# A change to a kernel

A Trainium2 kernel in Tile for eight cores. Each change is traced through the code before it is run; then its result is given, and at the end why.

## The inputs

From the reference program:

~~~python
D_MODEL = 1024
BATCH = 1
SEQ = 512
DEPTH = 2
DEC_BATCH = 1
DEC_SEQ = 512
PAST_LEN = 128
GRID_W = 64
QBLK = 128
N_MEM = 256
EPS = 1e-6
ROPE_THETA = 10000.0
A_HEADS = 8
A_KV_HEADS = 2
A_GROUP = A_HEADS // A_KV_HEADS
A_DIM = 64
B_HEADS = 4
B_DIM = 64
B_VDIM = 2 * B_DIM
A_Q = A_HEADS * A_DIM
A_KV = A_KV_HEADS * A_DIM
B_QK = B_HEADS * 2 * B_DIM
B_V = B_HEADS * B_VDIM
EVEN_IN = A_Q + 2 * A_KV + 2 * B_QK + B_V
EVEN_MIX = A_HEADS * A_DIM + B_HEADS * B_VDIM
C_HEADS = 16
C_Q_RANK = 384
C_KV_RANK = 256
C_NOPE = 64
C_ROPE = 32
C_VDIM = 64
ODD_IN = C_Q_RANK + C_KV_RANK + C_ROPE
C_MIX = C_HEADS * C_VDIM
X_HEADS = 4
X_DIM = D_MODEL // X_HEADS
D_FF = ((-(-8 * D_MODEL // 3) + 255) // 256) * 256
N_EVEN = (DEPTH + 1) // 2
N_ODD = DEPTH // 2
kernel_name = 'hybrid_gqa_diff_mla_encoder'
~~~

The reference program's inputs, by name, type and shape, before any split over the cores:

~~~text
x_prompt: bfloat16 [1, 512, 1024]
x_sample: bfloat16 [1, 512, 1024]
mem_prompt: bfloat16 [1, 256, 1024]
mem_sample: bfloat16 [1, 256, 1024]
norm_mix: bfloat16 [2, 1024]
e_w_in: bfloat16 [1, 1024, 2304]
e_q_norm: bfloat16 [1, 64]
e_k_norm: bfloat16 [1, 64]
e_lam_q1: bfloat16 [1, 64]
e_lam_k1: bfloat16 [1, 64]
e_lam_q2: bfloat16 [1, 64]
e_lam_k2: bfloat16 [1, 64]
e_subln: bfloat16 [1, 128]
e_w_out: bfloat16 [1, 1024, 1024]
o_w_in: bfloat16 [1, 1024, 672]
o_q_norm: bfloat16 [1, 384]
o_kv_norm: bfloat16 [1, 256]
o_w_uq: bfloat16 [1, 384, 1536]
o_w_ukv: bfloat16 [1, 256, 2048]
o_w_out: bfloat16 [1, 1024, 1024]
norm_cross: bfloat16 [2, 1024]
norm_mem: bfloat16 [2, 1024]
w_cq: bfloat16 [2, 1024, 1024]
w_ckv: bfloat16 [2, 1024, 2048]
w_co: bfloat16 [2, 1024, 1024]
norm_ffn: bfloat16 [2, 1024]
w_gu: bfloat16 [2, 1024, 5632]
w_down: bfloat16 [2, 2816, 1024]
final_norm: bfloat16 [1024]
~~~

## The kernel

This version passes the check below. Parts that the changes do not touch are left out, as marked.

~~~python
import contextlib
import functools
import math
import numpy as np
from concourse import mybir, bass
from concourse.masks import make_identity
from concourse.libnrt import (
    TRN2_NUM_CORES_PER_NODE as NODE,
    PhysicalAddress,
    get_dma_mask_from_physical,
    logical_to_physical_core_id,
)
BF = mybir.dt.bfloat16
F16 = mybir.dt.float16
F32 = mybir.dt.float32
AL = mybir.AluOpType
AF = mybir.ActivationFunctionType
AX = mybir.AxisListType
EPS = 1e-6
def input_shard_spec():
    return {
        "o_w_uq": (None, None, ("core_b", "hbm")),
        "o_w_ukv": (None, None, ("core_b", "hbm")),
        "w_down": (None, "hbm", None),
    }
# ... lines 26 to 45 left out
def exchange(tc, group, src_of, dst_of, out, include_self=True):
    exchange_pieces(tc, group, [(src_of, dst_of, out)], include_self)
def exchange_pieces(tc, group, pieces, include_self=True):
    same = plan(group, 0, include_self) == plan(group, 1, include_self)
    nw = group if include_self else group - 1
    per = 16 // nw
    with tc.collective(
        replica_groups=[list(range(8))], shared_outs=[o for _, _, o in pieces], sems=len(pieces),
        alternate_barrier_sems=True
    ) as cc:
        for arm in tc.SwitchCoreId([mybir.EngineType.Pool], n=NODE if same else 4 * NODE):
            rank, writes = plan(group, arm.node_id_4 & 1, include_self)[arm.pa.phys]
            for r, (src_of, dst_of, out) in zip(cc.sems, pieces):
                tr = []
                for q, pd, m in writes:
                    pa = PhysicalAddress.from_phys(pd)
                    tr.append(
                        bass.RemoteDMATransfer(
                            dma_engine_mask=m,
                            srcs=[src_of(q)],
                            dsts=[bass.Dst(dst_of(rank), rid=pa.rid, pnc=pa.pnc, write_sem=r.sem)],
                        )
                    )
                cc.remote_dma_fused(tr)
        for r, (src_of, dst_of, out) in zip(cc.sems, pieces):
            cc.wait_inc(r, per * nw, acquire=[out])
def gather0(tc, pieces):
    with tc.collective(
        replica_groups=[list(range(8))], shared_outs=[o for _, _, o in pieces], sems=len(pieces),
        alternate_barrier_sems=True
    ) as cc:
        for arm in tc.SwitchCoreId([mybir.EngineType.Pool], n=4 * NODE):
            rank = arm.logical % 8
            ps = arm.pa.phys
            phys_of = [logical_to_physical_core_id(lg, arm.node_id_4 & 1, trn_type="TRN2") for lg in range(NODE)]
            pd = phys_of[arm.logical - rank]
            free = get_dma_mask_from_physical(ps, pd)
            mine = [e for e in range(16) if free >> e & 1][:8]
            pa = PhysicalAddress.from_phys(pd)
            for r, (src, dst_of, out) in zip(cc.sems, pieces):
                cc.remote_dma_fused([
                    bass.RemoteDMATransfer(
                        dma_engine_mask=sum(1 << e for e in mine),
                        srcs=[src],
                        dsts=[bass.Dst(dst_of(rank), rid=pa.rid, pnc=pa.pnc, write_sem=r.sem)],
                    )
                ])
            if rank == 0:
                for r, (src, dst_of, out) in zip(cc.sems, pieces):
                    cc.wait_inc(r, 8 * len(mine), acquire=[out])
def rope_tables():
    S, GW = 512, 64
    f = (np.float32(10000.0) ** (-np.arange(16, dtype=np.float32) / np.float32(16))).astype(np.float32)
    r = np.repeat(np.arange(S // GW, dtype=np.float32), GW)
    c = np.tile(np.arange(GW, dtype=np.float32), S // GW)
    ax = np.concatenate([r[:, None] * f, c[:, None] * f], axis=-1).astype(np.float32)
    lin = (np.arange(S, dtype=np.float32)[:, None] * f).astype(np.float32)
    return ax, lin
class InOrder:
    def __init__(self, tc, eng):
        self.tc, self.eng = tc, eng
    def __getattr__(self, name):
        f = getattr(self.eng, name)
        def call(*a, **k):
            return self.tc.keep_in_program_order(f(*a, **k))
        return call
def kernel(tc, ins, outs):
    nc = tc.nc
    V, A, P, T, SY = nc.vector, nc.scalar, nc.gpsimd, InOrder(tc, nc.tensor), nc.sync
    V2, A2 = InOrder(tc, nc.vector), InOrder(tc, nc.scalar)
# ... lines 116 to 123 left out
    cT4 = nc.inline_tensor((np.tile(cT, (4, 1)) * sc_mla).astype(np.float32), name="cos_t4")
    sT4 = nc.inline_tensor((np.tile(sT, (4, 1)) * sc_mla).astype(np.float32), name="sin_t4")
# ... lines 126 to 137 left out
    ):
        stage = contextlib.ExitStack()
        ep = stage.enter_context(tc.sbuf_pool(name="e", bufs=1))
        def zt(shape, dt, name):
            return e0.tile(shape, dt, name=name)
        def pt(shape, dt, name):
            return cp.tile(shape, dt, name=name)
        def ct(shape, dt, name):
            return ep.tile(shape, dt, name=name)
        def rt(shape, dt, name, bufs=2, tag=None):
            return rp.tile(shape, dt, name=name, tag=tag or name, bufs=bufs)
        def et(shape, dt, name, bufs=2):
            return ep.tile(shape, dt, name=name, tag=name, bufs=bufs)
        def w8():
            return wp.tile([128, 4096], BF, name="w8", tag="w8")
        def mm_t(name="mm"):
            return pp.tile([128, 512], F32, name=name, tag="mm", bufs=4)
        def tp_t(shape, dt, tag="tp"):
            return pp.tile(shape, dt, name=tag, tag=tag, bufs=2)
# ... lines 157 to 162 left out
        A.dma_start(out=gv0[:], in_=ins["norm_mix"][:, :].rearrange("l (a b) -> (l a) b", b=128))
        for r0, n in ((0, "norm_mem"), (16, "norm_cross"), (32, "norm_ffn")):
            A.dma_start(out=gv[r0:r0 + 16, :], in_=ins[n][:, :].rearrange("l (a b) -> (l a) b", b=128))
        def x_load(n):
            v = ins[n][0].rearrange("(t p) d -> p t d", p=128)
            for c in range(4):
                SY.dma_start(out=xs[:, :, c * 256:(c + 1) * 256], in_=v[:, :, c * 256:(c + 1) * 256])
# ... lines 170 to 196 left out
        def load_in(cols):
            for dst, n, off in cols:
                w_, d0 = (wa, dst) if dst < 384 else (wb, dst - 384)
                SY.dma_start(out=w_[:, :, d0:d0 + n], in_=ew[:, :, bass.ds(off, n)])
# ... lines 201 to 203 left out
        def wload(src, n_a, n_c):
            t = w8()
            v = t[:, 0:n_a * n_c].rearrange("p (a c) -> p a c", a=n_a)
            if guard[0]:
                pin(P.memset(t[:, 0:1], 0.0))
                guard[0] = False
            st = 2 if n_a == 8 else 1
            for a in range(0, n_a, st):
                SY.dma_start(out=v[:, a:a + st], in_=src[:, a:a + st])
            return v
# ... lines 214 to 222 left out
        def load_ckv(l):
            src = ins["w_ckv"][l].rearrange("(a p) c -> p a c", p=128)
            v = ct([128, 8, 512], BF, f"wckv{l}")
            SY.dma_start(out=v[:, :, 0:256], in_=src[:, :, bass.ds(j * 256, 256)])
            SY.dma_start(out=v[:, :, 256:512], in_=src[:, :, bass.ds(1024 + j * 256, 256)])
            return v
# ... lines 229 to 232 left out
        SY.dma_start(out=sid_s[:], in_=sid[bass.ds(j, 1), :, :].rearrange("a p c -> p (a c)"))
        def load_sq(ap):
            v = ap.rearrange("(a p) c -> p a c", p=128)
            return [wload(v[:, 0:4, :], 4, 1024), wload(v[:, 4:8, :], 4, 1024)]
        def load_ffn(l):
            gu = ins["w_gu"][l].rearrange("(a p) c -> p a c", p=128)
            par = pid % 2
            gus = []
            for c0, n in ((0, 512), (512, 512), (1024, 384)):
                g = wload(gu[:, :, bass.ds(par * 1408 + c0, n)], 8, n)
                u = wload(gu[:, :, bass.ds(2816 + par * 1408 + c0, n)], 8, n)
                gus.append((g, u))
            dn = ins["w_down"][l].rearrange("(a p) c -> p a c", p=128)
            dns = [wload(dn[:, a:a + n, :], n, 1024) for a, n in ((0, 4), (4, 4), (8, 3))]
            return gus, dns
        def bcast(ap, n, name):
            t = ct([128, n], BF, name)
            SY.dma_start(out=t[:], in_=ap.to_broadcast([128, n]))
            return t
        def rstd_of(mean, w, name):
            r = rt([128, w], F32, name)
            t = rt([128, w], F32, name + "_t")
            V.tensor_scalar(t[:], mean, EPS, None, AL.add)
            P.tensor_tensor(out=r[:], in0=t[:], in1=mhalf[:, 0:w], op=AL.pow)
            return r
        gT = pt([128, 64], F32, "gT")
        def gain_T(src, c0, n):
            gps = tp_t([128, n], BF)
            T.transpose(gps[:], src[:], idb[0:n, 0:n])
            V.tensor_copy(gT[:, c0:c0 + n], gps[:])
# ... lines 263 to 268 left out
        def diff_mm(i, d):
            for k, src in enumerate((xh, xl)):
                T.matmul(dps[i][:], wb[:, d, i * 128:(i + 1) * 128], src[:, d, :],
                         start=(d == 0 and k == 0), stop=(d == 7 and k == 1))
        def small_tables():
# ... lines 274 to 281 left out
            gsub8 = zt([128, 128], F32, "gsub8")
            P.tensor_scalar(gsub8[:], smb[:, 128:256], 0.8, None, AL.mult)
            gq8 = ct([128, 64], F32, "gq8")
            P.tensor_scalar(gq8[:], smb[:, 0:64], 0.125, None, AL.mult)
            gk1 = smb[:, 64:128]
            return lp, gsub8, (gq8, gq8, gk1)
        for d in range(8):
            ps = tp_t([128, 512], BF, "pv" if d % 2 else "tp")
            for t in range(4):
                T.transpose(ps[:, t * 128:(t + 1) * 128], xs[:, t, d * 128:(d + 1) * 128], idb[:])
            pin(A.activation(xh[:, d, :], ps[:], AF.Copy, scale=gT[:, d:d + 1]))
            pin(V.scalar_tensor_tensor(xl[:, d, :], ps[:], gT[:, d:d + 1], xh[:, d, :], AL.mult, AL.subtract))
            if d >= 3:
                diff_mm(0, d - 3)
        sq = rt([128, 1024], BF, "sq", 2, tag="scr")
        sq2 = rt([128, 1024], BF, "sq2", 2, tag="scr")
        ss = ct([128, 4], F32, "ss")
        for t in range(4):
            if t % 2 == 0:
                pin(A.activation(sq[:], xs[:, t, :], AF.Square, scale=1.0 / 32.0, accum_out=ss[:, t:t + 1]))
            else:
                pin(V.tensor_tensor_reduce(sq2[:], xs[:, t, :], xs[:, t, :], 1.0 / 1024.0, 0.0, AL.mult, AL.add, ss[:, t:t + 1]))
        rx = rstd_of(ss[:], 4, "rx")
        def diags(r, n, name):
            ds_ = []
            for t in range(n):
                d_ = ct([128, 128], F32, f"{name}{t}")
                V.tensor_scalar(d_[:], idf[:], r[:, t:t + 1], None, AL.mult)
                ds_.append(d_)
            return ds_
        rxd = diags(rx, 4, "rxd")
# ... lines 313 to 319 left out
        def bc_rows(ds_, name):
            n = len(ds_)
            o = (ct if name == "rxb" else pt)([128, n * 128], F32, name)
            ps = mm_t()
            for t in range(n):
                T.matmul(ps[:, t * 128:(t + 1) * 128], ones[:], ds_[t][:], start=True, stop=True)
            V.tensor_copy(o[:], ps[:, 0:n * 128])
            return o
        ls = ct([128, 2], F32, "ls")
        V.tensor_reduce(ls[:], lp[:], axis=AX.X, op=AL.add)
        le = ct([128, 2], F32, "le")
        A.activation(le[:], ls[:], AF.Exp)
        nlam = zt([128, 1], F32, "nlam")
        V.tensor_tensor(out=nlam[:], in0=le[:, 1:2], in1=le[:, 0:1], op=AL.subtract)
        V.tensor_scalar(nlam[:], nlam[:], -0.2, None, AL.add)
        qgT = [arena[:, (4 + i) * 512:(5 + i) * 512] for i in range(2)]
        kg1 = arena[:, 6 * 512:7 * 512]
# ... lines 337 to 347 left out
        def mem_T(d):
            ps = tp_t([128, 256], BF, "pv" if d % 2 else "tp")
            for t in range(2):
                T.transpose(ps[:, t * 128:(t + 1) * 128], mem[:, t, d * 128:(d + 1) * 128], idb[:])
            A.activation(mh0[:, d, :], ps[:], AF.Copy, scale=gT[:, 16 + d:17 + d])
            V.scalar_tensor_tensor(ml0[:, d, :], ps[:], gT[:, 16 + d:17 + d], mh0[:, d, :], AL.mult, AL.subtract)
            A.activation(mh1[:, d, :], ps[:], AF.Copy, scale=gT[:, 24 + d:25 + d])
        def mem_stats():
            ssm = ct([128, 2], F32, "ssm")
            A.activation(sq[:], mem[:, 0, :], AF.Square, scale=1.0 / 32.0, accum_out=ssm[:, 0:1])
            V.tensor_tensor_reduce(sq2[:], mem[:, 1, :], mem[:, 1, :], 1.0 / 1024.0, 0.0, AL.mult, AL.add, ssm[:, 1:2])
            rm = rstd_of(ssm[:], 2, "rm")
            rmd = diags(rm, 2, "rmd")
            return rm, rmd
        def diff_out():
            rxb = bc_rows(rxd, "rxb")
            for ps, hi, lo, s in ((dps[0], qdh, qdl, 0.125), (dps[1], kdh, kdl, 1.0)):
                f = et([128, 512], F32, "dqk", 1)
                V.scalar_tensor_tensor(f[:], ps[:], s, rxb[:], AL.mult, AL.mult)
                A.copy(hi[:], f[:])
                V.tensor_tensor(out=lo[:], in0=f[:], in1=hi[:], op=AL.subtract)
        for t in range(4):
# ... lines 370 to 380 left out
            qk = et([128, 384], F32, "qk")
            A.activation(qk[:], ps[:, 0:384], AF.Copy, scale=rx[:, t:t + 1])
            A.copy(vgh[:, t, 0:64], qk[:, 192:256])
            V.tensor_tensor(out=vgl[:, t, 0:64], in0=qk[:, 192:256], in1=vgh[:, t, 0:64], op=AL.subtract)
# ... lines 385 to 389 left out
            sh = et([128, 3], F32, "sh")
            V.tensor_reduce(sh[:], s3[:], axis=AX.X, op=AL.add)
            rh = rstd_of(sh[:], 3, "rh")
            for h in range(3):
# ... lines 394 to 397 left out
            for i, xx in enumerate((x0, x1, x0, x1)):
                half = (0, 1, 1, 0)[i] * 32
                trig = cs[:, t, half:half + 32].unsqueeze(1).to_broadcast([128, 3, 32])
                (V if i < 2 else P).tensor_tensor(out=u[i][:], in0=xx, in1=trig, op=AL.mult)
            ro = et([128, 3, 64], F32, "ro")
            rv = ro[:].rearrange("p h (i two) -> p h i two", two=2)
            V.tensor_tensor(out=rv[:, :, :, 0], in0=u[0][:], in1=u[1][:], op=AL.subtract)
            P.tensor_tensor(out=rv[:, :, :, 1], in0=u[2][:], in1=u[3][:], op=AL.add)
            z = qk16[:, t]
            A.copy(z[:, 0:3, 0:64], ro[:])
# ... lines 408 to 410 left out
        def gqa_T():
            for i, dst in enumerate((qgT[0], qgT[1], kg1)):
                ps = tp_t([128, 512], F16)
                for t in range(4):
                    T.transpose(ps[:, t * 128:(t + 1) * 128], qk16[:, t, i, :], id16[:])
                V.tensor_copy(dst[:], ps[:])
            ps = tp_t([128, 512], F16)
            for t in range(4):
                T.transpose(ps[0:64, t * 128:(t + 1) * 128], qk16[:, t, 3, 0:64], id16[:])
            V.tensor_copy(kg2[0:64, :], ps[0:64, :])
        rmb = bc_rows(rmd, "rmb")
        def cross_kv(l, srcs, w, kv):
            for b in range(2):
# ... lines 424 to 428 left out
                if l == 0:
# ... lines 430 to 432 left out
                    V.tensor_tensor(out=kv[:, 1, b, :], in0=f[:], in1=kv[:, 0, b, :], op=AL.subtract)
                else:
                    V.scalar_tensor_tensor(kv[:, 0, b, :], ps[:, 0:256], 0.0625, rmb[:], AL.mult, AL.mult)
            for t in range(2):
                ps = mm_t()
                for d in range(8):
                    for k, src in enumerate(srcs):
                        T.matmul(ps[:, 0:256], src[:, d, t * 128:(t + 1) * 128], w[:, d, 256:512],
                                 start=(d == 0 and k == 0), stop=(d == 7 and k == len(srcs) - 1))
                A.activation(kv[:, 2 - l, t, :], ps[:, 0:256], AF.Copy, scale=rm[:, t:t + 1])
        kv0 = rt([128, 3, 2, 256], F16, "kv0", 3, tag="x")
        cross_kv(0, (mh0, ml0), wckv[0], kv0)
        kva0 = pt([128, 4, 3, 2, 256], F16, "kva0")
        kva1 = pt([128, 4, 2, 2, 256], F16, "kva1")
        exchange(tc, 4, lambda q: kv0[:], lambda r: kva0[:, r], kva0[:])
        stage.close()
        wp = stack.enter_context(tc.sbuf_pool(name="w", bufs=10, reuse_waits="tile"))
        stage = contextlib.ExitStack()
        ep = stage.enter_context(tc.sbuf_pool(name="e2", bufs=1, reuse_waits="tile"))
        guard[0] = True
        w_eo = load_sq(ins["e_w_out"][0])
        w_cq = [load_sq(ins["w_cq"][0])]
        wckv1 = load_ckv(1)
        w_co = [load_sq(ins["w_co"][0])]
        def a0_max(qt, u, S):
            nm = et([128, 1], F32, "nm", 6)
            V2.tensor_reduce(nm[:], S[:], axis=AX.X, op=AL.max, negate=True)
            return nm
        def a0_exp(qt, u, S, nm):
            p = et([128, 512], F16 if u < 2 else F32, "p16" if u < 2 else "p32", 4 if u < 2 else 3)
            if u < 2:
                A2.activation(p[:], S[:], AF.Exp, bias=nm[:])
                return p, None
            sm = et([128, 1], F32, "sm", 4)
            A2.activation(p[:], S[:], AF.Exp, bias=nm[:], accum_out=sm[:])
            return p, sm
        def transpose_p(p, nb, dt, ident):
            ps = tp_t([128, nb * 128], dt)
            for k in range(nb):
                T.transpose(ps[:, k * 128:(k + 1) * 128], p[:, k * 128:(k + 1) * 128], ident[:])
            return ps
        ot = ct([128, 4, 2, 2, 128], F16, "ot")
        acc = {}
        def a0_scores(qt, u):
# ... lines 477 to 479 left out
            S = mm_t()
            if u < 2:
                T.matmul(S[:], qgT[u][:, qs], kg1[:], start=True, stop=False)
                T.matmul(S[:], qgT[u][0:64, qs], kg2[0:64, :], start=False, stop=True)
                return S
            cs_ = slice((u - 2) * 64, (u - 1) * 64)
            T.matmul(S[:], sid_s[:], dist_s[:, 384 - qt * 128:896 - qt * 128], start=True, stop=False)
            T.matmul(S[:], qdh[cs_, qs], kdh[cs_, :], start=False, stop=False)
            T.matmul(S[:], qdh[cs_, qs], kdl[cs_, :], start=False, stop=False)
            T.matmul(S[:], qdl[cs_, qs], kdh[cs_, :], start=False, stop=True)
            return S
        def a0_turn(qt, u, p, sm):
            if u < 2:
                tps = transpose_p(p, 4, F16, id16)
                pT = et([128, 512], F16, "pT", 3)
                (A2.copy if u == 0 or qt == 3 else V2.tensor_copy)(pT[:], tps[:])
                return (pT,)
            tps = transpose_p(p, 4, F32, idf)
            ph = et([128, 512], F16, "ph", 3)
            pl = et([128, 512], F16, "pl", 3)
            A2.copy(ph[:], tps[:])
            V2.tensor_tensor(out=pl[:], in0=tps[:], in1=ph[:], op=AL.subtract)
            return ph, pl, sm
        def a0_values(qt, u, *pt_):
            if u < 2:
# ... lines 505 to 511 left out
                if u == 1:
                    rg = et([128, 2, 1], F32, "rg")
                    V2.reciprocal(rg[:], og[:, :, 64:65])
                    V2.tensor_tensor(out=of[:, 0:128].rearrange("p (a b) -> p a b", a=2), in0=og[:, :, 0:64],
                                     in1=rg[:].to_broadcast([128, 2, 64]), op=AL.mult)
                    st = acc.pop(qt)
                    oh = et([128, 2, 256], F16, "oh")
                    def fin0():
                        V2.scalar_tensor_tensor(of[:, 128:256], st["od"][:], st["ro"][:], gsub8[:], AL.mult, AL.mult)
                        A2.copy(oh[:, 0, :], of[:])
                    def fin1():
                        V2.tensor_tensor(out=oh[:, 1, :], in0=of[:], in1=oh[:, 0, :], op=AL.subtract)
                    def fin2():
                        tps = tp_t([128, 2, 2, 128], F16)
                        for b in range(2):
                            for k in range(2):
                                T.transpose(tps[:, b, k, :], oh[:, k, b * 128:(b + 1) * 128], id16[:])
                        A2.copy(ot[:, qt], tps[:])
# ... lines 530 to 532 left out
            r = et([128, 1], F32, "rs", 4)
            V2.reciprocal(r[:], sm[:])
            if u == 2:
                acc[qt] = {"of": et([128, 256], F32, "of"), "od_": tp_t([128, 2, 128], F32, "pv"), "r0": r}
            od_ = acc[qt]["od_"]
            o = od_[:, u - 2, :]
            for k in range(4):
                ks = slice(k * 128, (k + 1) * 128)
                T.matmul(o, ph[:, ks], vdh[:, k, :], start=(k == 0), stop=False)
                T.matmul(o, ph[:, ks], vdl[:, k, :], start=False, stop=False)
                T.matmul(o, pl[:, ks], vdh[:, k, :], start=False, stop=(k == 3))
            if u == 3:
                od = et([128, 128], F32, "od")
                nr = et([128, 1], F32, "nr")
                V2.tensor_tensor(out=nr[:], in0=r[:], in1=nlam[:], op=AL.mult)
                V2.tensor_scalar(od[:], od_[:, 0, :], acc[qt]["r0"][:], None, AL.mult)
                V2.scalar_tensor_tensor(od[:], od_[:, 1, :], nr[:], od[:], AL.mult, AL.add)
                od2 = et([128, 128], F32, "od2")
                so = et([128, 1], F32, "so")
                V2.tensor_tensor_reduce(od2[:], od[:], od[:], 1.0 / 128.0, 0.0, AL.mult, AL.add, so[:])
                acc[qt]["od"], acc[qt]["ro"] = od, rstd_of(so[:], 1, "ro_")
            return []
        def pipeline(order, scores, smax, sexp, turn, values, ahead, fill=None):
            units = [(qt, u) for qt in range(4) for u in order]
            n = len(units)
            S = [scores(*units[i]) for i in range(ahead)]
            nm, probs, turned, later = {}, {}, [], []
            def mx(i):
                nm[i] = smax(*units[i], S[i])
            def ex(i):
                probs[i] = sexp(*units[i], S[i], nm[i])
# ... lines 564 to 568 left out
            for i in range(n + 1):
# ... lines 570 to 572 left out
                if i < n:
                    turned.append(turn(*units[i], *probs[i]))
                if k < n:
                    ex(k)
                if k + 1 < n:
                    S.append(scores(*units[k + 1]))
                for _, f in [x_ for x_ in later if x_[0] <= i]:
                    f()
                later = [x_ for x_ in later if x_[0] > i]
                if i > 0:
                    later += [(i + d_, f) for d_, f in values(*units[i - 1], *turned[i - 1])]
                    for _, f in [x_ for x_ in later if x_[0] <= i]:
                        f()
                    later = [x_ for x_ in later if x_[0] > i]
            for _, f in later:
                f()
        pipeline((2, 3, 0, 1), a0_scores, a0_max, a0_exp, a0_turn, a0_values, 3)
        ora = pt([128, 4, 2, 2, 128], F16, "ora")
        exchange(tc, 4, lambda q: ot[:, q], lambda r: ora[:, r], ora[:])
        kv1 = rt([128, 2, 2, 256], F16, "kv1", 3, tag="x")
        cross_kv(1, (mh1,), wckv1, kv1)
        exchange(tc, 4, lambda q: kv1[:], lambda r: kva1[:, r], kva1[:])
        stage.close()
        ep = stack.enter_context(tc.sbuf_pool(name="late", bufs=1, reuse_waits="tile"))
        def wrow(w, i):
            return w[i // 4][:, i % 4, :]
        PIECES = ((0, 512), (512, 256), (768, 256))
        def proj_part(pss, terms, lo_, hi_):
            for (c0, n), ps in zip(PIECES, pss):
                for i in range(lo_, hi_):
                    T.matmul(ps[:, 0:n], terms[i][0], terms[i][1][:, c0:c0 + n], start=(i == 0),
                             stop=(i == len(terms) - 1))
        def residual_T(xin, terms, goff, hl=False, scale=None, pss=None, begun=0, mid=None):
            x = rt([128, 1024], F32, "x", 3)
            ss_ = rt([128, 3], F32, "ssx")
            hT = rt([128, 1280], F16, "hT") if goff is not None else None
            hv = hT[:, 0:1024].rearrange("p (a b) -> p a b", a=8) if goff is not None else None
            lo = rt([128, 8, 128], F16, "hTl", 4, tag="big2") if hl else None
            back = []
            for pi, (c0, n) in enumerate(PIECES):
                ps = mm_t() if pss is None else pss[pi]
                for i in range(begun, len(terms)):
                    l_, w = terms[i]
                    T.matmul(ps[:, 0:n], l_, w[:, c0:c0 + n], start=(i == 0), stop=(i == len(terms) - 1))
                for f in back:
                    f()
                back = []
                xp = x[:, c0:c0 + n]
                if scale is None:
                    V.tensor_tensor(out=xp, in0=xin[:, c0:c0 + n], in1=ps[:, 0:n], op=AL.add)
                else:
                    V2.scalar_tensor_tensor(xp, ps[:, 0:n], scale[:], xin[:, c0:c0 + n], AL.mult, AL.add)
                if mid and pi == 0:
                    mid()
                def turn_x(c0=c0, n=n):
                    nb, d0 = n // 128, c0 // 128
                    tp = tp_t([128, nb, 128], F32)
                    for d in range(nb):
                        T.transpose(tp[:, d, :], x[:, c0 + d * 128:c0 + (d + 1) * 128], idf[:])
                    if hl:
                        for d in range(nb):
                            g = gT[:, goff + d0 + d:goff + d0 + d + 1]
                            A.activation(hv[:, d0 + d, :], tp[:, d, :], AF.Copy, scale=g)
                            V.scalar_tensor_tensor(lo[:, d0 + d, :], tp[:, d, :], g, hv[:, d0 + d, :],
                                                   AL.mult, AL.subtract)
                    else:
                        g = gT[:, goff + d0:goff + d0 + nb].unsqueeze(2).to_broadcast([128, nb, 128])
                        V.tensor_tensor(out=hv[:, d0:d0 + nb, :], in0=tp[:], in1=g, op=AL.mult)
                if goff is not None:
                    back.append(turn_x)
                scr = rt([128, 512], F32, "scr", 2)
                A.activation(scr[:, 0:n], xp, AF.Square, scale=1.0 / 32.0, accum_out=ss_[:, pi:pi + 1])
            for f in back:
                f()
            st = rt([128, 1], F32, "ssum")
            V.tensor_reduce(st[:], ss_[:], axis=AX.X, op=AL.add)
            r = rstd_of(st[:], 1, "rx1")
            return x, [hT, hv, lo, st], r
        DR = ((0, 6), (6, 8))
        def cross(l, x, hs, rx_):
            hl = l == 0
            srcs = [hs[1], hs[2]] if hl else [hs[1]]
            qh = rt([128, 8, 128], F16, "cqh", 4, tag="big2")
            ql = rt([128, 8, 128], F16, "cql", 4, tag="big2") if hl else None
            oT = rt([128, 8, 128], F16, "oT", 4, tag="big2")
            kva, ki, li, vi = (kva0, 0, 1, 2) if l == 0 else (kva1, 0, None, 1)
            def q_mm(h, ps, drs):
                for a_, b_ in drs:
                    for k, src in enumerate(srcs):
                        for cb in range(2):
                            c0 = h * 256 + cb * 128
                            for d in range(a_, b_):
                                T.matmul(ps[:, cb * 128:(cb + 1) * 128], wrow(w_cq[l], d)[:, c0:c0 + 128],
                                         src[:, d, :], start=(d == 0 and k == 0 and cb == 0),
                                         stop=(d == 7 and k == len(srcs) - 1 and cb == 1))
            def q_out(h, ps):
                v = ps[:, 0:256].rearrange("p (a b) -> p a b", a=2)
                A.copy(qh[:, h * 2:h * 2 + 2, :], v)
                if hl:
                    V.tensor_tensor(out=ql[:, h * 2:h * 2 + 2, :], in0=v, in1=qh[:, h * 2:h * 2 + 2, :],
                                    op=AL.subtract)
            def scores(h):
                S = mm_t()
                prs = [(qh, ki), (qh, li), (ql, ki)] if hl else [(qh, ki)]
                seq = [(a_, kva[:, h, b_, cb, :], cb) for a_, b_ in prs for cb in range(2)]
                for i, (a_, kk, cb) in enumerate(seq):
# ... lines 679 to 681 left out
                nm = rt([128, 1], F32, "cnm", 4)
                V.tensor_scalar(nm[:], mx[:], rx_[:], -1.0, AL.mult, AL.mult)
                p = rt([128, 256], F32, "cp", 3)
                sm = rt([128, 1], F32, "csm", 4)
                A.activation(p[:], S[:, 0:256], AF.Exp, bias=nm[:], scale=rx_[:], accum_out=sm[:])
                r = rt([128, 1], F32, "crs", 4)
                V.reciprocal(r[:], sm[:])
                pn = rt([128, 256], F16, "cpn", 4)
                V.tensor_scalar(pn[:], p[:], r[:], None, AL.mult)
                return pn
            def turn(pn):
                tps = transpose_p(pn, 2, F16, id16)
                pT = rt([128, 256], F16, "cpT", 3)
                V.tensor_copy(pT[:], tps[:])
                return pT
            def values(h, pT):
                o = tp_t([128, 2, 128], F32, "pv")
                for b in range(2):
                    for m in range(2):
                        T.matmul(o[:, b, :], kva[:, h, vi, m, b * 128:(b + 1) * 128],
                                 pT[:, m * 128:(m + 1) * 128], start=(m == 0), stop=(m == 1))
                A.copy(oT[:, h * 2:h * 2 + 2, :], o[:])
# ... lines 704 to 708 left out
                q_out(h, qp[h])
            pns, pTs = {}, {}
            def q_all(h):
                ps = mm_t()
                q_mm(h, ps, ((0, 8),))
                q_out(h, ps)
            pns[0] = scores(0)
            q_all(2)
            pns[1] = scores(1)
            q_all(3)
            pns[2] = scores(2)
            pTs[0] = turn(pns[0])
            pns[3] = scores(3)
            pTs[1] = turn(pns[1])
            values(0, pTs[0])
            values(1, pTs[1])
            terms = [(oT[:, d, :], wrow(w_co[l], d)) for d in range(8)]
            pss = [mm_t() for _ in range(3)]
            proj_part(pss, terms, 0, 4)
            pTs[2] = turn(pns[2])
            pTs[3] = turn(pns[3])
            values(2, pTs[2])
            values(3, pTs[3])
            return residual_T(x, terms, 48 + 8 * l, pss=pss, begun=4)
        def ffn(l, x, hs, rx_, goff):
            hT = hs[0]
            diag = rt([128, 128], F32, "diag", 1)
            V.tensor_scalar(diag[:], idf[:], rx_[:], None, AL.mult)
            hp = arena[:, 3088:4368]
            def swap():
                rps = tp_t([128, 128], F32)
                T.matmul(rps[:], ones[:], diag[:], start=True, stop=True)
                A.copy(hT[:, 1024:1280].bitcast(F32), rps[:])
                hT32, hp32 = hT[:].bitcast(F32), hp.bitcast(F32)
                exchange(tc, 2, lambda q: hT32, lambda r: hp32, hp32, include_self=False)
            gus, dns = w_ffn[l]
            act = arena[:, 0:2816].rearrange("p (s h t) -> p s h t", s=2, h=11)
            hv = [t[:, 0:1024].rearrange("p (a b) -> p a b", a=8) for t in (hT, hp)]
            row = [t[:, 1024:1280].bitcast(F32).unsqueeze(1) for t in (hT, hp)]
            def gu(slot, h0, n, drs):
                ps = pp.tile([128, 2, 2, 128], F32, name="gu", tag="mm", bufs=4)
                for a_, b_ in drs:
                    if a_ == 6:
                        swap()
                    for i in range(n):
                        c0 = ((h0 + i) % 4) * 128
                        for k in range(2):
                            w = gus[(h0 + i) // 4][k]
                            for d in range(a_, b_):
                                T.matmul(ps[:, k, i, :], w[:, d, c0:c0 + 128], hv[slot][:, d, :],
                                         start=(d == 0 and i == 0 and k == 0), stop=(d == 7 and i == n - 1 and k == 1))
                rb = row[slot].to_broadcast([128, n, 128])
                gs = et([128, 2, 128], F32, "gs")
                th = et([128, 2, 128], F32, "th")
                V.tensor_tensor(out=gs[:, 0:n], in0=ps[:, 0, 0:n, :], in1=rb, op=AL.mult)
                A.activation(th[:, 0:n], gs[:, 0:n], AF.Tanh, scale=0.5)
                V.scalar_tensor_tensor(th[:, 0:n], th[:, 0:n], 1.0, gs[:, 0:n], AL.add, AL.mult)
                V.scalar_tensor_tensor(act[:, slot, h0:h0 + n, :], th[:, 0:n], 0.5, ps[:, 1, 0:n, :], AL.mult, AL.mult)
            gu(0, 0, 2, DR)
            for slot, h0 in ((0, 2), (0, 4), (0, 6), (1, 0), (1, 2), (1, 4), (1, 6), (1, 8), (1, 10), (0, 8)):
                gu(slot, h0, min(2, 11 - h0), ((0, 8),))
            xr = rt([128, 1024], F32, "xr", 3, tag="x")
            part = [rt([128, 512], F32, f"part{n}", 4, tag="big2") for n in range(2)]
            recv = [rt([128, 512], F32, f"recv{n}", 4, tag="big2") for n in range(2)]
            for n in range(2):
                if n == 1:
                    gu(0, 10, 1, ((0, 8),))
                ps = tp_t([128, 512], F32, "pv")
                for hb in range(11):
                    T.matmul(ps[:], act[:, 1, hb, :], wrow(dns, hb)[:, n * 512:(n + 1) * 512],
                             start=(hb == 0), stop=(hb == 10))
                (A.copy if n == 0 else V.tensor_copy)(part[n][:], ps[:])
            exchange_pieces(tc, 2, [(functools.partial(lambda n, q: part[n][:], n),
                                     functools.partial(lambda n, r: recv[n][:], n), recv[n][:]) for n in range(2)],
                            include_self=False)
            def join(n):
                sl = slice(n * 512, (n + 1) * 512)
                V2.scalar_tensor_tensor(xr[:, sl], recv[n][:], rx_[:], x[:, sl], AL.mult, AL.add)
            join(0)
            return residual_T(xr, [(act[:, 0, hb, :], wrow(dns, hb)) for hb in range(11)], goff, scale=rx_,
                              mid=functools.partial(join, 1))
        terms = [(ora[:, s, b, k, :], wrow(w_eo, b * 4 + s)) for s in range(4) for b in range(2) for k in range(2)]
        st_ = residual_T(xo, terms, 32, hl=True)
        w_ffn = [load_ffn(0)]
        st_ = cross(0, *st_)
        ow = ins["o_w_in"][0].rearrange("(a p) c -> p a c", p=128)
        w_oi = [wload(ow[:, 0:4, :], 4, 672), wload(ow[:, 4:8, :], 4, 672)]
        wuq = ct([128, 3, 384], BF, "wuq")
        SY.dma_start(out=wuq[:], in_=ins["o_w_uq"][0].rearrange("(a p) c -> p a c", p=128))
        wukv = ct([128, 2, 512], BF, "wukv")
        SY.dma_start(out=wukv[:], in_=ins["o_w_ukv"][0].rearrange("(a p) c -> p a c", p=128))
        cosT = ct([128, 512], F32, "cosT")
        sinT = ct([128, 512], F32, "sinT")
        SY.dma_start(out=cosT[:], in_=cT4[:, :])
        SY.dma_start(out=sinT[:], in_=sT4[:, :])
        csl = ct([128, 32], F32, "csl")
        SY.dma_start(out=csl[:], in_=csL[bass.ds(j * 128, 128), :])
        g_oq = bcast(ins["o_q_norm"][0:1, :], 384, "goq")
        g_okv = bcast(ins["o_kv_norm"][0:1, :], 256, "gokv")
        g_fin = bcast(ins["final_norm"][:].unsqueeze(0), 1024, "gfin")
        w_oo = load_sq(ins["o_w_out"][0])
        w_cq.append(load_sq(ins["w_cq"][1]))
        x, hs, rx_ = ffn(0, *st_, 8)
        hT = hs[1]
        c1, c2, c3 = mm_t(), mm_t(), mm_t()
        for ps, o_, n in ((c3, 640, 32), (c1, 0, 384), (c2, 384, 256)):
            for d in range(8):
                T.matmul(ps[:, 0:n], hT[:, d, :], wrow(w_oi, d)[:, o_:o_ + n], start=(d == 0), stop=(d == 7))
        em = rt([128, 1], F32, "em")
        V.tensor_scalar(em[:], hs[3][:], EPS, EPS, AL.add, AL.mult)
        def c_var(ps, n, out):
            st = rt([128, 1], F32, "cst")
            scr = rt([128, 512], F32, "scr", 2)
            A.activation(scr[:, 0:n], ps[:, 0:n], AF.Square, scale=float(1.0 / math.sqrt(n)), accum_out=st[:])
            P.tensor_tensor(out=out, in0=st[:], in1=em[:], op=AL.add)
        cKo = ct([128, 384], F16, "cKo")
        cQo = ct([128, 384], F16, "cQo")
        c16 = ct([128, 768], F16, "c16")
        kx = c3[:, 0:32].rearrange("p (i two) -> p i two", two=2)
        kt = [ct([128, 16], F32, f"kt{i}") for i in range(4)]
        for i, (xx, tr) in enumerate(((0, 0), (1, 1), (0, 1), (1, 0))):
            V.tensor_tensor(out=kt[i][:], in0=kx[:, :, xx], in1=csl[:, tr * 16:tr * 16 + 16], op=AL.mult)
        kro = ct([128, 32], F32, "kro")
        ko = kro[:].rearrange("p (i two) -> p i two", two=2)
        V.tensor_tensor(out=ko[:, :, 0], in0=kt[0][:], in1=kt[1][:], op=AL.subtract)
        V.tensor_tensor(out=ko[:, :, 1], in0=kt[2][:], in1=kt[3][:], op=AL.add)
        V.tensor_scalar(c16[:, 640:768].rearrange("p (r c) -> p r c", r=4),
                        kro[:].unsqueeze(1).to_broadcast([128, 4, 32]), rx_[:], None, AL.mult)
        tq = rt([128, 1], F32, "tq")
        c_var(c1, 384, tq[:])
        rq2 = rt([128, 1], F32, "rq2")
        P.tensor_tensor(out=rq2[:], in0=tq[:], in1=mhalf[:, 0:1], op=AL.pow)
        tkv = rt([128, 1], F32, "tkv")
        c_var(c2, 256, tkv[:])
        rkv2 = rt([128, 1], F32, "rkv2")
        P.tensor_tensor(out=rkv2[:], in0=tkv[:], in1=mhalf[:, 0:1], op=AL.pow)
        V.scalar_tensor_tensor(c16[:, 0:384], c1[:, 0:384], rq2[:], g_oq[:], AL.mult, AL.mult)
        V.scalar_tensor_tensor(c16[:, 384:640], c2[:, 0:256], rkv2[:], g_okv[:], AL.mult, AL.mult)
        for b0, dst in ((0, cQo), (3, cKo)):
            tps = tp_t([128, 3, 128], F16)
            for b in range(3):
                T.transpose(tps[:, b, :], c16[:, (b0 + b) * 128:(b0 + b + 1) * 128], id16[:])
            A.copy(dst[:, 0:384], tps[:].rearrange("p a b -> p (a b)"))
        cKr = arena[:, 0:1536].rearrange("p (r c) -> p r c", r=4)
        cQr = arena[:, 1536:1536 + 4 * 384].rearrange("p (r c) -> p r c", r=4)
        cKo32, cQo32, cKr32, cQr32 = (v.bitcast(F32) for v in (cKo[:], cQo[:], cKr, cQr))
        exchange_pieces(tc, 4, [(lambda q: cQo32, lambda r: cQr32[:, r], cQr32),
                                (lambda q: cKo32, lambda r: cKr32[:, r], cKr32)])
        guard[0] = True
        w_co.append(load_sq(ins["w_co"][1]))
        w_ffn.append(load_ffn(1))
        cK = cKr.rearrange("p t (a b) -> p t a b", a=3)
        cQ = cQr.rearrange("p t (a b) -> p t a b", a=3)
        wsw = ct([128, 3, 4, 16, 2], BF, "wsw")
        wu5 = wuq[:].rearrange("p a (h c) -> p a h c", c=96)
        for b in range(3):
            wr = wu5[:, b, :, 64:96].rearrange("p h (i two) -> p h i two", two=2)
            P.tensor_copy(wsw[:, b, :, :, 0], wr[:, :, :, 1])
            P.tensor_copy(wsw[:, b, :, :, 1], wr[:, :, :, 0])
        wrp = ct([128, 3, 4, 32], BF, "wrp")
        P.tensor_copy(wrp[:], wu5[:, :, :, 64:96])
        wqn = ct([128, 3, 4, 64], BF, "wqn")
        P.tensor_copy(wqn[:], wu5[:, :, :, 0:64])
        wkn = ct([128, 2, 4, 64], BF, "wkn")
        P.tensor_copy(wkn[:], wukv[:].rearrange("p a (h c) -> p a h c", c=128)[:, :, :, 0:64])
        qh_ = [ct([128, 512], F16, f"mq{i}") for i in range(4)]
        kh_ = [ct([128, 512], F16, f"mk{i}") for i in range(4)]
        pr1, pr2 = mm_t(), mm_t()
        for b in range(3):
            T.matmul(pr1[:], wrp[:, b].rearrange("p h c -> p (h c)"), cQ[:, :, b, :], start=(b == 0), stop=(b == 2))
        for b in range(3):
            T.matmul(pr2[:], wsw[:, b].rearrange("p h i two -> p (h i two)"), cQ[:, :, b, :],
                     start=(b == 0), stop=(b == 2))
        r1 = rt([128, 512], F32, "r1", 2, tag="scr")
        r2 = rt([128, 512], F32, "r2", 2, tag="scr")
        V2.tensor_tensor(out=r1[:], in0=pr1[:], in1=cosT[:], op=AL.mult)
        V2.tensor_tensor(out=r2[:], in0=pr2[:], in1=sinT[:], op=AL.mult)
        rr = ct([128, 512], F16, "rr")
        V2.tensor_tensor(out=rr[:], in0=r1[:], in1=r2[:], op=AL.add)
        for i in range(4):
            (V2 if i < 2 else P).tensor_copy(qh_[i][64:96, :], rr[32 * i:32 * i + 32, :])
        for pr_ in range(2):
            ps = mm_t()
# ... lines 892 to 894 left out
            for k in range(2):
                A.activation(qh_[pr_ * 2 + k][0:64, :], ps[64 * k:64 * k + 64, :], AF.Copy, scale=float(sc_mla))
        for i in range(4):
            (V2.tensor_copy if i < 2 else P.tensor_copy)(
                kh_[i][64:96, :].rearrange("p (a b) -> p a b", a=4), cK[64:96, :, 2, :])
        for pr_ in range(2):
            ps = mm_t()
            for b in range(2):
                T.matmul(ps[:], wkn[:, b, pr_ * 2:pr_ * 2 + 2].rearrange("p h c -> p (h c)"),
                         cK[:, :, b, :], start=(b == 0), stop=(b == 1))
            V2.tensor_copy(kh_[pr_ * 2][0:64, :], ps[0:64, :])
            A.copy(kh_[pr_ * 2 + 1][0:64, :], ps[64:128, :])
        vm = ct([128, 4, 4, 65], F16, "vm")
        P.memset(vm[:, :, :, 64:65], 1.0)
        def mla_v():
            for t in range(4):
                ps = mm_t()
                for b in range(2):
                    T.matmul(ps[:, 0:256], cK[:, t, b, :],
                             wukv[:, b, :].rearrange("p (h c) -> p h c", c=128)[:, :, 64:128], start=(b == 0), stop=(b == 1))
                (A.copy if t % 2 else V.tensor_copy)(vm[:, t, :, 0:64], ps[:, 0:256].rearrange("p (h c) -> p h c", c=64))
        otm = ct([128, 4, 2, 128], F16, "otm")
        accm = {}
        def mla_scores(qt, i):
            qs = slice(qt * 128, (qt + 1) * 128)
            S = mm_t()
            T.matmul(S[:], qh_[i][0:96, qs], kh_[i][0:96, :], start=True, stop=True)
            return S
        def mla_max(qt, i, S):
            mx = rt([128, 1], F32, "mmx", 6)
            V2.tensor_reduce(mx[:], S[:], axis=AX.X, op=AL.max, negate=True)
            return mx
        def mla_exp(qt, i, S, nm):
            p = et([128, 512], F16, "p16", 4)
            A2.activation(p[:], S[:], AF.Exp, bias=nm[:])
            return (p,)
        def mla_turn(qt, i, p):
            tps = transpose_p(p, 4, F16, id16)
            pT = rt([128, 512], F16, "pT", 3)
            if i % 2 == 1:
                A2.copy(pT[:], tps[:])
            else:
                V2.tensor_copy(pT[:], tps[:])
            return (pT,)
        def mla_values(qt, i, pT):
            if i == 0:
                accm[qt] = (et([128, 256], F16, "om"), tp_t([128, 4, 65], F32, "pv"))
            om, o = accm[qt]
            for k in range(4):
                T.matmul(o[:, i, :], pT[:, k * 128:(k + 1) * 128], vm[:, k, i, :], start=(k == 0), stop=(k == 3))
            if i == 3:
                ro4 = rt([128, 4, 1], F32, "ro4")
                V2.reciprocal(ro4[:], o[:, :, 64:65])
                V2.tensor_tensor(out=om[:].rearrange("p (h c) -> p h c", c=64), in0=o[:, :, 0:64],
                                 in1=ro4[:].to_broadcast([128, 4, 64]), op=AL.mult)
                def fin():
                    tps = tp_t([128, 2, 128], F16)
                    for b in range(2):
                        T.transpose(tps[:, b, :], om[:, b * 128:(b + 1) * 128], id16[:])
                    A2.copy(otm[:, qt], tps[:])
                return [(1, fin)]
            return []
        pipeline((0, 1, 2, 3), mla_scores, mla_max, mla_exp, mla_turn, mla_values, 3, mla_v)
        orm = ct([128, 4, 2, 128], F16, "orm")
        exchange(tc, 4, lambda q: otm[:, q], lambda r: orm[:, r], orm[:])
        st_ = residual_T(x, [(orm[:, s, b, :], wrow(w_oo, s * 2 + b)) for s in range(4) for b in range(2)], 40)
        st_ = cross(1, *st_)
        x, _, r = ffn(1, *st_, None)
        y = ct([128, 2, 512], BF, "y")
        xg = rt([128, 1024], F32, "xg", 3, tag="x")
        for c0, n in ((0, 512), (512, 256), (768, 256)):
            V.tensor_tensor(out=xg[:, c0:c0 + n], in0=x[:, c0:c0 + n], in1=g_fin[:, c0:c0 + n], op=AL.mult)
        V.tensor_scalar(y[:, 0, :], xg[:, 0:512], r[:], None, AL.mult)
        A.activation(y[:, 1, :], xg[:, 512:1024], AF.Copy, scale=r[:])
        yas = [w8()[:].rearrange("p (a c) -> p a c", a=8) for _ in range(2)]
        gather0(tc, [(y[:, n, :], functools.partial(lambda ya, q: ya[:, q, :], yas[n]), yas[n]) for n in range(2)])
        with tc.If(pid == 0):
            for n in range(2):
                for b in range(2):
                    SY.dma_start(
                        out=outs[b][0].rearrange("(j p) d -> p j d", p=128)[:, :, n * 512:(n + 1) * 512],
                        in_=yas[n][:, b * 4:b * 4 + 4, :],
                    )
~~~

## The check

Each version is built for the chip and then run in the instruction-level simulator with its race detector on. The run must end, and the outputs must be finite and agree with the reference within bounds. A version can fail by a data race, a semaphore race, a deadlock, NaN or inf, wrong values, a read of memory that it has not written, or a refusal by the build. The simulator fills memory that was never written with NaN and refuses most reads of bytes that still belong to an earlier tile. Tile gives a tile its slot at its first write; tiles of one tag take their slots in the order in which the code first writes them, while other ready work may be reordered; a deadlock over slots is found when the kernel is built.

## Change 1, to the kernel above

~~~diff
--- before.py
+++ after.py
@@ -602,7 +602,7 @@
                 for i in range(lo_, hi_):
                     T.matmul(ps[:, 0:n], terms[i][0], terms[i][1][:, c0:c0 + n], start=(i == 0),
                              stop=(i == len(terms) - 1))
-        def residual_T(xin, terms, goff, hl=False, scale=None, pss=None, begun=0, mid=None):
+        def residual_T(xin, terms, goff, hl=False, scale=None, pss=None, begun=0, mid=None, post=None):
             x = rt([128, 1024], F32, "x", 3)
             ss_ = rt([128, 3], F32, "ssx")
             hT = rt([128, 1280], F16, "hT") if goff is not None else None
@@ -622,6 +622,8 @@
                     V.tensor_tensor(out=xp, in0=xin[:, c0:c0 + n], in1=ps[:, 0:n], op=AL.add)
                 else:
                     V2.scalar_tensor_tensor(xp, ps[:, 0:n], scale[:], xin[:, c0:c0 + n], AL.mult, AL.add)
+                if post:
+                    post(c0, n, xp)
                 if mid and pi == 0:
                     mid()
                 def turn_x(c0=c0, n=n):
@@ -646,6 +648,8 @@
                 f()
             st = rt([128, 1], F32, "ssum")
             V.tensor_reduce(st[:], ss_[:], axis=AX.X, op=AL.add)
+            if post:
+                return st
             r = rstd_of(st[:], 1, "rx1")
             return x, [hT, hv, lo, st], r
         DR = ((0, 6), (6, 8))
@@ -730,7 +734,7 @@
             values(2, pTs[2])
             values(3, pTs[3])
             return residual_T(x, terms, 48 + 8 * l, pss=pss, begun=4)
-        def ffn(l, x, hs, rx_, goff):
+        def ffn(l, x, hs, rx_, goff, post=None):
             hT = hs[0]
             diag = rt([128, 128], F32, "diag", 1)
             V.tensor_scalar(diag[:], idf[:], rx_[:], None, AL.mult)
@@ -786,7 +790,7 @@
                 V2.scalar_tensor_tensor(xr[:, sl], recv[n][:], rx_[:], x[:, sl], AL.mult, AL.add)
             join(0)
             return residual_T(xr, [(act[:, 0, hb, :], wrow(dns, hb)) for hb in range(11)], goff, scale=rx_,
-                              mid=functools.partial(join, 1))
+                              mid=functools.partial(join, 1), post=post)
         terms = [(ora[:, s, b, k, :], wrow(w_eo, b * 4 + s)) for s in range(4) for b in range(2) for k in range(2)]
         st_ = residual_T(xo, terms, 32, hl=True)
         w_ffn = [load_ffn(0)]
@@ -807,7 +811,6 @@
         g_okv = bcast(ins["o_kv_norm"][0:1, :], 256, "gokv")
         g_fin = bcast(ins["final_norm"][:].unsqueeze(0), 1024, "gfin")
         w_oo = load_sq(ins["o_w_out"][0])
-        w_cq.append(load_sq(ins["w_cq"][1]))
         x, hs, rx_ = ffn(0, *st_, 8)
         hT = hs[1]
         c1, c2, c3 = mm_t(), mm_t(), mm_t()
@@ -855,6 +858,7 @@
         exchange_pieces(tc, 4, [(lambda q: cQo32, lambda r: cQr32[:, r], cQr32),
                                 (lambda q: cKo32, lambda r: cKr32[:, r], cKr32)])
         guard[0] = True
+        w_cq.append(load_sq(ins["w_cq"][1]))
         w_co.append(load_sq(ins["w_co"][1]))
         w_ffn.append(load_ffn(1))
         cK = cKr.rearrange("p t (a b) -> p t a b", a=3)
@@ -959,19 +963,34 @@
         exchange(tc, 4, lambda q: otm[:, q], lambda r: orm[:, r], orm[:])
         st_ = residual_T(x, [(orm[:, s, b, :], wrow(w_oo, s * 2 + b)) for s in range(4) for b in range(2)], 40)
         st_ = cross(1, *st_)
-        x, _, r = ffn(1, *st_, None)
-        y = ct([128, 2, 512], BF, "y")
-        xg = rt([128, 1024], F32, "xg", 3, tag="x")
-        for c0, n in ((0, 512), (512, 256), (768, 256)):
-            V.tensor_tensor(out=xg[:, c0:c0 + n], in0=x[:, c0:c0 + n], in1=g_fin[:, c0:c0 + n], op=AL.mult)
-        V.tensor_scalar(y[:, 0, :], xg[:, 0:512], r[:], None, AL.mult)
-        A.activation(y[:, 1, :], xg[:, 512:1024], AF.Copy, scale=r[:])
-        yas = [w8()[:].rearrange("p (a c) -> p a c", a=8) for _ in range(2)]
-        gather0(tc, [(y[:, n, :], functools.partial(lambda ya, q: ya[:, q, :], yas[n]), yas[n]) for n in range(2)])
+        xg = rt([128, 1280], F16, "xg", 2, tag="hT")
+        def gain(c0, n, xp):
+            V2.tensor_tensor(out=xg[:, c0:c0 + n], in0=xp, in1=g_fin[:, c0:c0 + n], op=AL.mult)
+        st = ffn(1, *st_, None, post=gain)
+        ms = rt([128, 1], F32, "ms")
+        V.tensor_scalar(ms[:], st[:], EPS, None, AL.add)
+        sd = rt([128, 1], F32, "sd")
+        A.activation(sd[:], ms[:], AF.Sqrt)
+        rf = rt([128, 1], F32, "rf")
+        V.reciprocal(rf[:], sd[:])
+        yas = [w8()[:].bitcast(F16).rearrange("p (a c) -> p a c", a=8) for _ in range(2)]
+        dsts = [yas[0], yas[1][:, :, 0:256], yas[1][:, :, 256:512]]
+        rg = ct([128, 8], F32, "rg8")
+        pieces = [(xg[:, c0:c0 + n], functools.partial(lambda d, q: d[:, q], d), d)
+                  for (c0, n), d in zip(PIECES, dsts)]
+        pieces.append((rf[:], lambda q: rg[:, q:q + 1], rg[:]))
+        gather0(tc, pieces)
+        yo = [w8()[:].rearrange("p (a c) -> p a c", a=8) for _ in range(2)]
         with tc.If(pid == 0):
             for n in range(2):
                 for b in range(2):
+                    for q in range(b * 4, b * 4 + 4):
+                        r_ = rg[:, q:q + 1]
+                        if q % 4 == 3:
+                            A.activation(yo[n][:, q, :], yas[n][:, q, :], AF.Copy, scale=r_)
+                        else:
+                            V.tensor_scalar(yo[n][:, q, :], yas[n][:, q, :], r_, None, AL.mult)
                     SY.dma_start(
                         out=outs[b][0].rearrange("(j p) d -> p j d", p=128)[:, :, n * 512:(n + 1) * 512],
-                        in_=yas[n][:, b * 4:b * 4 + 4, :],
+                        in_=yo[n][:, b * 4:b * 4 + 4, :],
                     )
~~~

### Trace

1. The hunks in order.
 - `residual_T` gains `post`. After each piece's `xp` is written it calls `post(c0, n, xp)`; with `post` set it returns `st` alone and skips `rstd_of`.
 - `ffn` passes `post` through.
 - `w_cq.append(load_sq(ins["w_cq"][1]))` moves from before `ffn(0, ...)` to after the latent `exchange_pieces`, behind `guard[0] = True` (tag `w8`, 10 slots).
 - Tail: `xg` becomes F16 [128,1280] in tag `hT`. `gain`, `ms`, `sd`, `rf` and `rg` are new. `y` goes. `gather0` carries four pieces instead of two. `yo` is two more `w8` tiles, and VectorE and ScalarE now work inside `tc.If(pid == 0)`.

2. `post` in the loop. The write of `xp` is `V2.scalar_tensor_tensor(xp, ps[:, 0:n], scale[:], ...)`, and `gain` is `V2.tensor_tensor(out=xg[:, c0:c0 + n], in0=xp, in1=g_fin[:, c0:c0 + n], ...)`. The trips are (0,512), (512,256) and (768,256), which write xg columns 0:512, 512:768 and 768:1024. Columns 1024:1280 stay unwritten. Does anything read them? The sources are `xg[:, c0:c0+n]` over the same `PIECES`, so 1024 is the upper end.

3. `mid` still runs at pi = 0, now after `gain`. `join(1)` writes `xr[:, 512:1024]`; trip 1 reads `xin[:, 512:768]`. All are V2 calls in program order, and `gain` needs nothing from `join(1)`. Data waits between them come from Tile's dependency tracking.

4. The return value. `ffn(1, ...)` ends in `return residual_T(...)`, so `st` is the [128,1] reduction. With `goff=None`, `hT`, `hv` and `lo` are None and `back` stays empty. `ffn(0, *st_, 8)` leaves `post=None` and still unpacks three values; so do the `cross` calls.

5. Slot of `xg` in tag `hT`, two slots. The hT tiles are: first residual h0, cross 0 h1, ffn 0 h2, the residual with goff 40 h3, cross 1 h4. ffn 1 makes none. `xg` is the sixth, so it needs h3's slot or another free one. Is h3 still needed when `gain` first writes? h3 is `hs[1]` in `cross(1)`, read by the query matmuls, and their results feed cross 1's output, which is ffn 1's input. h4, read by ffn 1's `gu` and `swap`, keeps the other slot. The write of xg therefore waits only on finished work. Size is 1280 F16, the tag's own size.

6. Moved weights. Numbering `w8` tiles in code order: w_eo 0–1, w_cq0 2–3, w_co0 4–5, ffn0 6–14 (g0 u0 g1 u1 g2 u2, then three dns), w_oi 15–16, w_oo 17–18, w_cq1 19–20, w_co1 21–22, ffn1 23–31. Taking w_cq1 after the latent exchange leaves its place in the tag's write order at 19–20. Its first tile follows u1 (tile 9), its second g2 (tile 10).

7. Is there a cycle through the guard? The first `wload` after `guard[0] = True` runs `pin(P.memset(t[:, 0:1], 0.0))`, now on tile 19 instead of 21. The memset needs u1 released, so it waits for ffn 0's gate matmuls through h0 = 6 (u1 covers blocks 4–7). Those precede ffn 0's output, which fed the latents of the exchange already ahead on Pool. The wait points backwards. The first SyncE load of tile 19 overwrites the memset's column and is ordered by the write-after-write.

8. Who reads `w_cq[1]`? Only `cross(1)` via `wrow(w_cq[l], d)`; parts of `cross` are left out, but its call stands after the append. List index 1 is still correct since only w_cq0 was appended before.

9. The norm factor. `ss_` sums squares with scale 1/32, so each is x²/1024 and `st` is the mean square. `ms = st + EPS`, `sd = Sqrt`, `rf = 1/sd`: the same quantity as `pow(mean + EPS, mhalf)`, if `mhalf` holds -0.5 as its name and use say (its fill is left out). The Trainium skill's page on ScalarE activation LUTs gives Sqrt at most 58 ULP measured on [1,2), far below bf16 rounding. The same page says the needed table load is placed by the compiler.

10. F16 range and accuracy. `xg` is x times a gain without the norm factor. Could it overflow? The `hT` tiles already hold x times a gain, unnormalised, in F16. Magnitudes in this residual stream have that scale, and F16 has more mantissa than the bf16 `y` it replaces.

11. Shapes of the gather. `w8()[:].bitcast(F16)` keeps 2 bytes, giving [128,8,512]. `yas[0][:, q]` is [128,512] against xg 0:512; `yas[1][:, :, 0:256][:, q]` is [128,256] against 512:768; the last takes 768:1024. `rg[:, q:q+1]` is [128,1] F32 against `rf`. No dtype changes, so no cast. `functools.partial` binds each `d`; the lambda for `rg` has no loop variable.

12. Counts. `sems=len(pieces)` is 4. Each of eight ranks, rank 0 included, sends each piece with `mine`, at most eight engines; rank 0 waits `8 * len(mine)` on each piece's own semaphore. For eight engines that is 64 per semaphore, with no sharing between pieces. The small [128,1] piece has 128 partitions and its own semaphore, so the large pieces cannot meet its wait.

13. Two pieces share the tile `yas[1]`. Columns 0:256 and 256:512 are disjoint for each q, and ranks write different q. `acquire=[out]` names each half, and all four waits are in the rank 0 arm. So every yas byte and all eight `rg` columns are covered before consumption.

14. Slots of `yas` and `yo`. yas are tiles 32–33, following 22 (w_co1's second) and 23 (g0 of ffn1). yo, 34–35, are first written in the `If` and follow 24 and 25. All those matmuls lie before `xg`. The yas tiles keep their own slots while read, so `yo` cannot overlay them.

15. The `If` body. For n = 0, b = 0: q = 0,1,2 on VectorE, q = 3 on ScalarE, then the store reads `yo[0][:, 0:4]`. For b = 1, q = 4..6 and 7, then columns 4:8. The last pair, n = 1, ends at q = 7. The store's two producers are ordered by Tile's waits. Operands are SBUF F16 in, bf16 out, a [128,1] F32 scale: legal on both engines. ScalarE uses Copy, which the skill's table-set page lists as filler in every set.

16. Does the branch work on three engines? Formerly only SyncE was inside it. `pid`'s definition is left out; the printed lines show nothing tying it to one engine. Other cores skip the block and never read their unwritten `yas`.

17. Space: `y` (2048 bytes a partition) goes; `rg8` and small [128,1] tiles arrive. `yo` adds no slots to `w8`.

18. Weighing. No fault was met. The riskiest new access is VectorE and ScalarE reading remotely written `yas` and `rg` inside the branch; it is closed by `cc.wait_inc(r, 8 * len(mine), acquire=[out])` over all four pieces. The remaining doubt is the multi-engine `If` and four semaphores in one collective. The expectation is a pass.

Verdict before the run: it passes the check (chance of passing: 80 in 100).

### Result

The version passed the check.

## Why change 1 passed

A near version deadlocked:

~~~text
concourse.bass_interp.DeadlockException: Deadlock detected!
Tile xg_6694 (needed by I-7576, InstTensorTensor from kernel.py::110) is waiting for a slot of tag 'x' of pool 'r' (bufs=3); all of that tag's slots are held by x_6650, x_7561, xr_7245.
If the tiles on a line above must be live at the same time, raise bufs= for their tag or give some of them another tag.
Core 0, ins I-7577, InstTensorScalarPtr from kernel.py::110 deadlocked waiting for instruction I-7576, InstTensorTensor from kernel.py::110 to start in instruction I-7577
[cut]
~~~

From that version to this one:

~~~diff
--- before.py
+++ after.py
@@ -964,5 +964,5 @@
         st_ = residual_T(x, [(orm[:, s, b, :], wrow(w_oo, s * 2 + b)) for s in range(4) for b in range(2)], 40)
         st_ = cross(1, *st_)
-        xg = rt([128, 1024], F16, "xg", 3, tag="x")
+        xg = rt([128, 1280], F16, "xg", 2, tag="hT")
         def gain(c0, n, xp):
             V2.tensor_tensor(out=xg[:, c0:c0 + n], in0=xp, in1=g_fin[:, c0:c0 + n], op=AL.mult)
~~~

The place that could most easily break is the slot of `xg`. Its first write is `gain` at piece 0, called by `post(c0, n, xp)`, and that call stands before `mid()`, which runs `join(1)`. `join(1)` still reads `x`, the input of `ffn(1, ...)`. `gain` and `join(1)` are both V2 calls, kept in program order.

In the near version `xg` was the next tile of tag `x`, three slots. The message says they are held by `x_6650`, `x_7561` and `xr_7245`: by their names and the order of their numbers around `xg_6694`, these are ffn 1's input, its residual result, and `xr`. `gain` (I-7576) waits for a slot. `x_6650` cannot be released before `join(1)`, the next V2 call after `gain` and by its number I-7577, which waits for I-7576 to start. That is a cycle.

`xg = rt([128, 1280], F16, "xg", 2, tag="hT")` removes it. Five hT tiles precede `xg`; with `goff` None, `ffn(1)` makes none. A slot it can take is that of the goff 40 residual's tile, last read by the query matmuls of `cross(1)`, whose results `gain` needs through the input of `ffn(1)`. The rule, a first write takes the slot and V2 keeps program order, comes from the section on the check and the code.

On a chip. No chip run of this version is shown, and a pass in the simulator leaves that open.

The trace in hindsight. The forecast was right. Step 5 decided it: five hT tiles before `xg`, and the goff 40 tile is read last in `cross(1)`. Step 3 saw that `gain` precedes `join(1)` and that `gain` needs no data from it, but the slot question that sinks the near version was left to step 5. Recounted: `w8` tiles 19 and 20 follow 9 (u1) and 10 (g2), yas 32–33 and yo 34–35, 2048 bytes for `y`, 64 per semaphore at eight engines. The waits of steps 12 and 13 are declared counts: by themselves they hold no engine, and later reads and writes of `out` wait for them. Steps 8, 9 and 16 rest on left-out lines: `cross`, `mhalf`, `pid`. The pass settles, for the simulator only, the doubts about the engines in the `If` and the four semaphores.

To carry over. When a new tile is first written inside a loop on an in-order engine, check that at least one slot of its tag can come free without waiting for a reader later in that engine's order, such as a `mid` callback placed after the write.
